# A change to a kernel

A Trainium2 kernel in raw Bass for eight cores. Each change is traced through the code before it is run; then its result is given, and at the end why.

## The inputs

From the reference program:

~~~python
D_MODEL = 1024
BATCH = 4
SEQ = 4096
DEPTH = 1
CHUNK = 64
N_META = 16
Q_BLOCK = 128
D_CONV = 512
CONV_WIDTH = 31
N_HEADS = 8
QK_NOPE = 64
QK_ROPE = 32
V_HEAD = 64
D_ATTN = N_HEADS * V_HEAD
Q_LORA = 384
KV_LORA = 256
ROPE_THETA = 10000.0
D_MIX = D_CONV + D_ATTN
D_IN = 2 * D_CONV + Q_LORA + KV_LORA + QK_ROPE
D_FF = 2816
FFN_CONV_WIDTH = 3
EPS = 1e-6
NEG = -1e30
def setup_inputs(seed: int = 0) -> dict:
    key = jax.random.key(seed)
    ks = jax.random.split(key, 24)
    f32 = jnp.float32
    def nrm(k, shape, scale):
        return jax.random.normal(k, shape, f32) * scale
    def gain(k, shape):
        return 1.0 + 0.02 * jax.random.normal(k, shape, f32)
    L = DEPTH
    return {
        'x': jax.random.normal(ks[0], (BATCH, SEQ, D_MODEL), f32),
        'meta_tokens': nrm(ks[1], (N_META, D_MODEL), 1.0),
        'mix_norm_g': gain(ks[2], (L, D_MODEL)),
        'w_in': nrm(ks[3], (L, D_MODEL, D_IN), D_MODEL ** -0.5),
        'q_norm_g': gain(ks[4], (L, Q_LORA)),
        'w_uq': nrm(ks[5], (L, Q_LORA, N_HEADS * (QK_NOPE + QK_ROPE)), Q_LORA ** -0.5),
        'kv_norm_g': gain(ks[6], (L, KV_LORA)),
        'w_ukv': nrm(ks[7], (L, KV_LORA, N_HEADS * (QK_NOPE + V_HEAD)), KV_LORA ** -0.5),
        'conv_w': nrm(ks[8], (L, CONV_WIDTH, D_CONV), CONV_WIDTH ** -0.5),
        'conv_b': nrm(ks[9], (L, D_CONV), 0.02),
        'conv_ln_g': gain(ks[10], (L, D_CONV)),
        'conv_ln_b': nrm(ks[11], (L, D_CONV), 0.02),
        'conv_out_g': gain(ks[12], (L, D_CONV)),
        'attn_out_g': gain(ks[13], (L, D_ATTN)),
        'w_out': nrm(ks[14], (L, D_MIX, D_MODEL), D_MIX ** -0.5),
        'ffn_norm_g': gain(ks[15], (L, D_MODEL)),
        'w_ffn_up': nrm(ks[16], (L, D_MODEL, 2 * D_FF), D_MODEL ** -0.5),
        'ffn_conv_w': nrm(ks[17], (L, FFN_CONV_WIDTH, 2 * D_FF), FFN_CONV_WIDTH ** -0.5),
        'ffn_conv_b': nrm(ks[18], (L, 2 * D_FF), 0.02),
        'w_ffn_down': nrm(ks[19], (L, D_FF, D_MODEL), D_FF ** -0.5),
        'final_norm_g': gain(ks[20], (D_MODEL,)),
    }
~~~

## The kernel

This version passes the check below. Parts that the changes do not touch are left out, as marked.

~~~python
import numpy as np
import ml_dtypes
from contextlib import ExitStack
import concourse.bass as bass
import concourse.mybir as mybir
from concourse.bass_utils import run_bass_kernel_spmd
F32 = mybir.dt.float32
BF = mybir.dt.bfloat16
AF = mybir.ActivationFunctionType
ALU = mybir.AluOpType
D = 1024
SEG = 512
SEGW = SEG + 2
NQ = 4 * SEGW
HALO = 32
NOWN = 2048
NPRE = 2048
NMETA = 16
NK = NPRE + NMETA + NOWN
KOWN = NPRE + NMETA
EPS = 1e-6
SCALE = 96 ** -0.5
NEGM = -30000.0
V_GOUT = 0
V_CB = 8
V_LG = V_CB + 16
V_LB = V_LG + 16
V_FW = V_LB + 16
V_FB = V_FW + 132
NV = V_FB + 44
class Arena:
    def __init__(self, nc, lo=16512, hi=229344):
        self.nc = nc
        self.lo = lo
        self.hi = hi
        self.n = 0
    def _size(self, shape, dt):
        n = 1
        for x in shape[1:]:
            n *= x
        b = n * (2 if dt == BF else 4)
        return (b + 31) // 32 * 32
    def up(self, name, shape, dt=F32):
        sz = self._size(shape, dt)
        off = self.lo
        self.lo += sz
        assert self.lo <= self.hi, ("SBUF overflow", name, self.lo, self.hi)
        self.n += 1
        return self.nc.alloc_sbuf_tensor_at("%s_%d" % (name, self.n), list(shape), dt, offset=off)
    def down(self, name, shape, dt=F32):
        sz = self._size(shape, dt)
        self.hi -= sz
        assert self.lo <= self.hi, ("SBUF overflow", name, self.lo, self.hi)
        self.n += 1
        return self.nc.alloc_sbuf_tensor_at("%s_%d" % (name, self.n), list(shape), dt, offset=self.hi)
def blocks_of(n, bs=128):
    return [(r, min(bs, n - r)) for r in range(0, n, bs)]
def build():
    nc = bass.Bass("TRN2", target_bir_lowering=False)
    es = ExitStack()
    def dram(name, shape, dt=F32, out=False):
        return nc.dram_tensor(name, list(shape), dt, kind="ExternalOutput" if out else "ExternalInput")
# ... lines 63 to 70 left out
    maskq_d = dram("maskq", [17, NQ], BF)
    ident_d = dram("ident", [128, 128], BF)
    cpat_d = dram("cpat", [128, 164], BF)
    wtab_d = dram("wtab", [128, 16, 36])
# ... lines 75 to 88 left out
    h1_d = nc.dram_tensor("h1_spill", [NOWN, D], F32, kind="Internal")
    A = Arena(nc)
    ident = A.up("ident", [128, 128], BF)
    cpat = A.up("cpat", [128, 164], BF)
    identf = A.up("identf", [128, 128])
# ... lines 94 to 97 left out
    stat1 = A.up("stat1", [128, 34 * 3])
    statu = A.up("statu", [128, 50 * 3])
    statc = A.up("statc", [128, 3, 34])
    statf = A.up("statf", [128, 18 * 3])
# ... lines 102 to 109 left out
    ps = es.enter_context(nc.psum_tensor("ps", [128, 8, 512], F32))
    psb = ps.bitcast(BF)
    mark_persist = A.lo
    ckvnT = A.up("ckvnT", [128, 2, NK], BF)
    mark_krot = A.lo
    krotT = A.up("krotT", [32, NK], BF)
    A.lo = mark_krot
    ropeq = A.up("ropeq", [128, 4, SEGW])
# ... lines 118 to 124 left out
    R = A.up("R", [128, 16, 4, 136], BF)
    def rg(g):
        return g % 4 * 4 + g // 4
    mark_R = A.lo
    T = A.up("T", [128, 16, 36, 32], BF)
# ... lines 130 to 141 left out
    junk = A.up("junk", [128, D], BF)
    junku = A.up("junku", [128, 384], BF)
    nbs = [A.up("nb%d" % i, [128, D], BF) for i in range(2)]
    nTs = [A.up("nT%d" % i, [128, 8, 512], BF) for i in range(3)]
    latkv = [A.up("latkv%d" % i, [128, 256], BF) for i in range(2)]
    latq = [A.up("latq%d" % i, [128, 384], BF) for i in range(2)]
    krot_sb = [A.up("krotsb%d" % i, [128, 32], BF) for i in range(2)]
    rtmp = A.up("rtmp", [128, 4, 16])
    sig_sb = [A.up("sig%d" % i, [128, 512]) for i in range(2)]
# ... lines 151 to 155 left out
    NX = len(xts)
# ... lines 157 to 212 left out
    def sem(name):
        return es.enter_context(nc.semaphore(name))
    def other_block(n):
        return (xp_d, n * 128, 128, "other", n, n * 128, None, n, None)
    def own_block(n):
        return (xw_d, n * 128, 128, "own", n, KOWN + n * 128, n * 128, 17 + n, 1 + n)
# ... lines 219 to 236 left out
    def units_of(b):
        return [n for n in (kv_at.get(b), q_at.get(b)) if n is not None]
    at_block = {(blk[3], blk[4]): b for b, blk in enumerate(B1)}
    NT_SLOT = [0, 1, 2, 1]
    GL = []
# ... lines 242 to 248 left out
    GLU_OF_SEG = [4, 8, 12, 20]
    GLU_OF_HALO = 16
    NWGLU = [4, 6, 7, 9, 10, 12, 13, 15]
    def nT_of(b):
        _, _, nb, kind, n = B1[b][:5]
        if kind == "own":
            return nTs[NT_SLOT[n // 4]][:, :, n % 4 * 128:n % 4 * 128 + nb]
        if kind == "halo":
            return nTs[0][:, :, 0:nb]
        return nTp[n % 2][:, :, 0:nb]
    def nT_readers(b):
        _, _, _, kind, n = B1[b][:5]
        if kind == "other" and n >= 2:
            return units_of(at_block["other", n - 2])[-1] + 1, 0
        if kind == "halo":
            return units_of(at_block["own", 3])[-1] + 1, 4
        if (kind, n) == ("own", 12):
            return units_of(at_block["own", 7])[-1] + 1, 8
        return 0, 0
    def on_dve(b):
        return b < 14 and b % 2 == 1
    def n_dve(b):
        return sum(on_dve(x) for x in range(b))
    def n_act(b):
        return b - n_dve(b)
# ... lines 274 to 297 left out
    s_nTb = sem("nT_copied_dve")
    s_plat = sem("lat_product")
    s_usq = sem("lat_squared")
    s_ume = sem("lat_mean_eps")
    s_urc = sem("lat_rstd")
    s_rope = sem("krot_parts")
    s_lat = sem("lat_normed")
    s_pltr = sem("lat_transposed")
    s_latT = sem("latT_copied")
    s_pglu = sem("glu_product")
    s_sig = sem("glu_sigmoid")
    s_glu = sem("glu_done")
    END1 = [(s_nT, n_act(NB1)), (s_nTb, n_dve(NB1)), (s_latT, NU1), (s_lat, NU1), (s_glu, 20), (s_pltr, NU1), (s_pglu, 20), (s_nb, NB1)]
    CU = [(s, v) for s in range(3) for v in range(4)] + [(3, -1)] + [(3, v) for v in range(4)]
    STAT_AFTER = {5: 0, 9: 1, 12: 2}
    TURN_AFTER = {7: 0, 11: 1, 14: 2}
    s_ysp = sem("conv_squared_pool")
    def on_pool(x):
        return CU[x][1] in (1, 3)
    def squares(x, pool):
        return sum(on_pool(y) == pool for y in range(x + 1))
    def slot_free(s, v):
        return (4 * s + v - 6) // 4 + 1
# ... lines 321 to 342 left out
    def last_conv_unit(s):
        return max(x for x, cu in enumerate(CU) if cu[0] == s)
    def tok_cols(tile, halo, kc, k, r):
        return halo[:, kc, :] if k < 0 else tile[:, kc, k * SEG + r:k * SEG + r + 128]
# ... lines 347 to 354 left out
    def key_unit(pr, c0, eng):
        return ("K", pr, c0, NMETA if c0 == NPRE else SEG, eng)
    def value_unit(pr, i):
        return ("V", pr, v_sets[i], NMETA if i == 4 else 128, "dve")
    def query_unit(h, k):
        return ("Q", h, k, 8 if k < 0 else SEG, "dve")
# ... lines 361 to 384 left out
    def evictions(un):
        return 1 if un[0] in ("V", "S", "N") or (un[0] == "Q" and un[2] < 0) else 2 if un[0] == "K" else 3
# ... lines 387 to 399 left out
    def slot_units(h, k):
        return [x for x in attention_units(h) if x[2] == k]
    def slot_supply(pr, h, k, eng):
        return [key_unit(pr, k * SEG, eng), query_unit(h, k), key_unit(pr, KOWN + k * SEG, eng), value_unit(pr, k), value_unit(pr, 5 + k)]
# ... lines 404 to 457 left out
    NG, NE = len(gidx), len(eidx)
    bank7_before = {u: bank7[i - 1] for i, u in enumerate(bank7) if i >= 1}
    def needed(un):
        _, h, k, grp, first, last = un
        tiles = {(m[0] // SEG * SEG if m[0] < NPRE else NPRE if m[0] == NPRE else KOWN + (m[0] - KOWN) // SEG * SEG) for m in grp}
        us = [supply_of[("K", h // 2, c0)] for c0 in tiles] + [supply_of[("Q", h, k)]]
        return (max([act_at[x] for x in us if x in act_at], default=0), max([kv_at3[x] for x in us if x in kv_at3], default=0),
                max(q_at3[x] for x in us if x in q_at3))
    def needed_values(un):
        return max(kv_at3[supply_of[("V", un[1] // 2, m[2] if un[0] == "H" else m[3])]] for m in un[3])
# ... lines 468 to 482 left out
    NSP = [5, 6, 5]
    NPROD = len(nprod_at)
    DOWN_BANK = [4, 0, 2, 6]
    def up_bank(m):
        return 2 * ((m + 1) % 3)
    UPU = [(j, k) for j in range(22) for k in range(4)]
# ... lines 489 to 524 left out
    def sp_phases(e, s, n0, count):
        if n0 == 0:
            e.wait_ge(s_glu, GLU_OF_SEG[s])
        for n in range(n0, n0 + count):
            f, gm = n // 4, n % 4
            e.dma_start(R[f * 32:f * 32 + 32, 4 * gm:4 * gm + 4, s, 8:136], uT[gm * 32:gm * 32 + 32, :, s, f, :]).then_inc(s_rel[s], 16)
    def sp_program(e):
        e.dma_start(xts[0][:], xp_d.ap()[0:128, :]).then_inc(s_x[0], 16)
        e.dma_start(gin[:], gin_d.ap()).then_inc(s_gin, 16)
        e.dma_start(ident[:], ident_d.ap()).then_inc(s_ident, 16)
        for b, (src, row, nb, kind, n, kcol, wcol, ck, cq) in enumerate(B1):
            if b >= NX:
                e.wait_ge(s_nb, b - NX + 1)
            if b >= 1:
                e.dma_start(xts[b % NX][:nb], src.ap()[row:row + nb, :]).then_inc(s_x[b % NX], 16)
            if b == 2:
                e.dma_start(gkv[:], gkv_d.ap()).then_inc(s_gains, 16)
# ... lines 542 to 562 left out
        for i in range(4):
            e.dma_start(KTs[i][64:96, :], krotT[:, :]).then_inc(s_msk, 16)
            for (r0, r1) in ((0, 16), (16, 17)):
                e.dma_start(KTs[i][96 + r0:96 + r1, :], maskk_d.ap()[r0:r1, :]).then_inc(s_msk, 16)
# ... lines 567 to 627 left out
    def pool_root(e, s):
        e.wait_ge(s_var, s + 1 if s < 3 else 5)
        if s == 3:
            e.tensor_tensor(lnh[:, 8:12], lnh[:, 4:8], mhalf[0:4, 0:1].broadcast_to([4, 4]), ALU.pow).then_inc(s_lrh, 1)
            e.wait_ge(s_lrh, 1)
        e.tensor_tensor(lns[:, 8:12], lns[:, 4:8], mhalf[:, 0:1].broadcast_to([128, 4]), ALU.pow).then_inc(s_lrs, 1)
        e.wait_ge(s_lrs, s + 1)
    def pool_program(e):
# ... lines 636 to 639 left out
        for t in range(STEPS1):
            b = t - 6
            if 0 <= b < NB1:
                nb = B1[b][2]
                for n in units_of(b):
                    e.wait_ge(s_usq, n + 1)
                    e.tensor_scalar(statu[:nb, 3 * n + 1:3 * n + 2], statu[:nb, 3 * n:3 * n + 1], EPS, None, ALU.add).then_inc(s_ume, 1)
                    e.wait_ge(s_ume, n + 1)
                    e.tensor_tensor(statu[:nb, 3 * n + 2:3 * n + 3], statu[:nb, 3 * n + 1:3 * n + 2], mhalf[:nb, 0:1], ALU.pow).then_inc(s_urc, 1)
            b = t - 1
            if 0 <= b < NB1:
# ... lines 651 to 686 left out
        for u in sorted(list(q_at3) + [s_at[s] - 10.5 for s in s_at] + [s_at[3] + 2.5, min(gidx) + 0.25]):
# ... lines 688 to 711 left out
            QT = QTs[h % 4]
# ... lines 713 to 733 left out
            e.wait_ge(s, v)
        for t in range(NF1 + 4):
            n = t
            if n < NF1:
                nb = F1B[n][2]
                e.wait_ge(s_oms, n + 1)
                e.tensor_tensor(statc[:nb, 2, 17 + n:18 + n], statc[:nb, 1, 17 + n:18 + n], mhalf[:nb, 0:1], ALU.pow).then_inc(s_orstd, 1)
            n = t - 3
            if 0 <= n < NF1:
                nb = F1B[n][2]
                e.wait_ge(s_hms, n + 1)
                e.tensor_tensor(statf[:nb, 3 * n + 2:3 * n + 3], statf[:nb, 3 * n + 1:3 * n + 2], mhalf[:nb, 0:1], ALU.pow).then_inc(s_hrc, 1)
        for m in range(88):
            j, k = UPU[m]
            if k == 0:
                if j == 0:
                    e.wait_ge(s_pmix, 2 * NF1)
                    for i in range(3):
                        e.wait_ge(s_spill[i], 64 * NSP[i])
                    e.wait_ge(s_pn2, NF1)
                    e.wait_ge(s_hsq, NF1)
                e.dma_start(wdn[:, j, :], wdn_d.ap()[:, j, :], max_dma_last_dim=8192).then_inc(s_wdn, 16)
            e.wait_ge(s_sg, m + 1)
            e.wait_ge(s_tap, 4 * m + 4)
            e.tensor_tensor(actT[:, j, k, 0:SEG - 2], sgs[m % 2][:, 0:SEG - 2], accs[m % 3][1][:, 2:SEG], ALU.mult).then_inc(s_act, 1)
            if k == 3 and j + 4 < 22:
                e.wait_ge(s_pux, j + 1)
                e.dma_start(wups[j % 4][:], wup_d.ap()[j + 4], max_dma_last_dim=8192).then_inc(s_wup[j % 4], 16)
        for n in range(16):
            e.wait_ge(s_dms, n + 1)
            e.tensor_tensor(statd[:, 3 * n + 2:3 * n + 3], statd[:, 3 * n + 1:3 * n + 2], mhalf[:, 0:1], ALU.pow).then_inc(s_drc, 1)
    def pe_stage1(e):
        e.wait_ge(s_ident, 16)
        glu_at = {gl[5]: m for m, gl in enumerate(GL)}
        for t in range(STEPS1):
            b = t - 7
            if 0 <= b < NB1:
                nb = B1[b][2]
                for n in units_of(b):
                    _, kind, k = U1[n]
                    tb = 2 + n % 2
                    e.wait_ge(s_lat, n + 1)
                    if n >= 2:
                        e.wait_ge(s_latT, n - 1)
                    if kind == "kv":
                        e.transpose(psb[:, tb, 0:nb], latkv[k % 2][:nb, 0:128], ident[:nb, :nb])
                        e.transpose(psb[:, tb, 128:128 + nb], latkv[k % 2][:nb, 128:256], ident[:nb, :nb])
                        e.transpose(psb[0:32, tb, 256:256 + nb], krot_sb[k % 2][:nb, 0:32], ident[:nb, :nb]).then_inc(s_pltr, 1)
                    else:
                        e.transpose(psb[:, tb, 0:nb], latq[k % 2][:nb, 0:128], ident[:nb, :nb])
                        e.transpose(psb[:, tb, 128:128 + nb], latq[k % 2][:nb, 128:256], ident[:nb, :nb])
                        e.transpose(psb[:, tb, 256:256 + nb], latq[k % 2][:nb, 256:384], ident[:nb, :nb]).then_inc(s_pltr, 1)
            if t in glu_at:
                m = glu_at[t]
                nT, last, i, k, ntok, _ = GL[m]
                e.wait_ge(s_nT, n_act(last + 1))
                e.wait_ge(s_nTb, n_dve(last + 1))
                if m == 0:
                    e.wait_ge(s_wglu, 128)
                if m >= 1:
                    e.wait_ge(s_glu, m)
                for kc in range(8):
                    e.matmul(ps[:, 6, 0:ntok], win[:, kc, i * 128:(i + 1) * 128], nT[:, kc, 0:ntok], start=(kc == 0), stop=(kc == 7))
                for kc in range(8):
                    mm = e.matmul(ps[:, 7, 0:ntok], win[:, kc, 512 + i * 128:512 + (i + 1) * 128], nT[:, kc, 0:ntok], start=(kc == 0), stop=(kc == 7))
                mm.then_inc(s_pglu, 1)
                if m >= 17:
                    pe_conv_unit(e, m - 17)
            b = t - 5
            if 0 <= b < NB1:
                nb, nT = B1[b][2], nT_of(b)
                if b == 0:
                    e.wait_ge(s_wkv, 16)
                if on_dve(b):
                    e.wait_ge(s_nTb, n_dve(b + 1))
                else:
                    e.wait_ge(s_nT, n_act(b + 1))
                for n in units_of(b):
                    _, kind, k = U1[n]
                    bank = 4 + n % 2
                    if n >= 2:
                        e.wait_ge(s_lat, n - 1)
                    if kind == "q" and k == 0:
                        e.wait_ge(s_wq, 16)
                    lo, w = (1408, 288) if kind == "kv" else (1024, 384)
                    for kc in range(8):
                        mm = e.matmul(ps[:nb, bank, 0:w], nT[:, kc, :], win[:, kc, lo:lo + w], start=(kc == 0), stop=(kc == 7))
                    mm.then_inc(s_plat, 1)
            b = t - 3
            if 0 <= b < NB1:
                nb = B1[b][2]
                e.wait_ge(s_nb, b + 1)
                if b >= 2:
                    if on_dve(b - 2):
                        e.wait_ge(s_nTb, n_dve(b - 1))
                    else:
                        e.wait_ge(s_nT, n_act(b - 1))
                for kc in range(8):
                    mm = e.transpose(psb[:, b % 2, kc * 128:kc * 128 + nb], nbs[b % 2][:nb, kc * 128:(kc + 1) * 128], ident[:nb, :nb])
                mm.then_inc(s_ptr, 1)
    def pe_conv_unit(e, x):
        s, v = CU[x]
        if x == 0:
            e.wait_ge(s_nT, n_act(NB1))
            e.wait_ge(s_nTb, n_dve(NB1))
            e.wait_ge(s_relh, 16 * 16)
        if x == 2:
            e.wait_ge(s_latT, NU1)
        if x == 4:
            e.wait_ge(s_lat, NU1)
        if v == 0:
            e.wait_ge(s_rel[s], 16 * 16)
        if s == 0:
            e.wait_ge(s_T, 4 * v + 4)
        if x >= 5:
            e.wait_ge(s_y, x - 4)
        if v < 0:
            for g in range(16):
                for m in range(1, 9):
                    mm = e.matmul(ps[:, x % 5, g * 4:g * 4 + 4], T[:, g, 4 * m:4 * m + 4, :].rearrange("p a b -> p (a b)"), R[:, rg(g), :, m - 1],
                                  start=(g == 0 and m == 1), stop=(m == 8), skip_group_check=True)
        else:
            for gi in range(4):
                g = 4 * v + gi
                for m in range(9):
                    mm = e.matmul(ps[:, x % 5, gi * 128:gi * 128 + 128], T[:, g, 4 * m:4 * m + 4, :].rearrange("p a b -> p (a b)"), R[:, rg(g), s, m:m + 128],
                                  start=(gi == 0 and m == 0), stop=(m == 8), skip_group_check=True)
        mm.then_inc(s_pcv, 1)
    def pe_stats(e, s):
        x = last_conv_unit(s)
        e.wait_ge(s_ybf, x + 1)
        e.wait_ge(s_ysq, squares(x, False))
        e.wait_ge(s_ysp, squares(x, True))
        if s >= 1:
            e.wait_ge(s_wm, s)
            e.wait_ge(s_var, s)
        for (c0, full, halo) in ((0, ybf, ybh), (4, ysq, ysh)):
            for g in range(16):
                mm = e.matmul(ps[:, 6, c0:c0 + 4], full[:, (4 * s + g // 4) % 6, g % 4, :], phase_mean, start=(c0 == 0 and g == 0), stop=(g == 15), skip_group_check=True)
            if s == 3:
                for g in range(16):
                    mm = e.matmul(ps[0:4, 6, 8 + c0:12 + c0], halo[:, g, :], phase_mean, start=False, stop=(g == 15), skip_group_check=True)
        mm.then_inc(s_pstat, 1)
    def pe_turn(e, s):
        e.wait_ge(s_wm, s + 1 if s < 3 else 5)
        e.wait_ge(s_wr, s + 1)
        e.wait_ge(s_idf, 1)
        for z in range(2):
            mm = e.transpose(ps[:, 7, 132 * z:132 * z + 128], wide[:, z, :], identf[:])
            if s == 3:
                mm = e.transpose(ps[:, 7, 132 * z + 128:132 * z + 132], wideh[:, z, :], identf[0:4, 0:4])
        return mm
    def pe_stage2(e):
        for x in range(3, 17):
            pe_conv_unit(e, x)
            if x in STAT_AFTER:
                if x == 5:
                    e.wait_ge(s_cpat, 16)
                    e.wait_ge(s_plat, NU1)
                    e.wait_ge(s_glu, 20)
                pe_stats(e, STAT_AFTER[x])
# ... lines 895 to 899 left out
    def pe_attention(e):
# ... lines 901 to 903 left out
        for t in range(len(U3) + 4):
            u = t
            if u in nprod_at:
                un = U3[u]
                if u in slot:
                    r = slot[u]
                    bank = 2 * (r % 3)
                    if r >= 3:
                        v = slot_user[r - 3]
# ... lines 913 to 916 left out
                else:
                    bank = 7
                    if u not in bank7_before:
                        e.wait_ge(s_mr, 3)
# ... lines 921 to 926 left out
                if un[0] == "K":
                    _, pr, c0, n, eng = un
                    for kc in range(2):
                        mm = e.matmul(ps[:, bank, 0:n], wk[:, kc, pr * 128:(pr + 1) * 128], ckvnT[:, kc, c0:c0 + n], start=(kc == 0), stop=(kc == 1))
                    mm.then_inc(s_prod, 1)
                elif un[0] == "V":
                    _, pr, vs, nk, eng = un
                    for i, bi in enumerate(vs):
                        for kc in range(2):
                            mm = e.matmul(ps[:nk, bank, i * 128:(i + 1) * 128], ckvnT[:, kc, v_cols[bi]:v_cols[bi] + nk], wv[:, kc, pr * 128:(pr + 1) * 128],
                                          start=(i == 0 and kc == 0), stop=(kc == 1), skip_group_check=True)
                    mm.then_inc(s_prod, 1)
# ... lines 939 to 949 left out
                else:
                    _, h, k, n, eng = un
                    for kc in range(3):
                        qin = cqnH[:, kc, :] if k < 0 else cqnT[:, kc, k * SEG:(k + 1) * SEG]
                        mm = e.matmul(ps[:, bank, 0:n], wuq[:, kc, h, :], qin, start=(kc == 0), stop=(kc == 2))
                    mm.then_inc(s_prod, 1)
            elif u in gidx:
# ... lines 957 to 968 left out
                KT, QT = KTs[h % 4], QTs[h % 4]
# ... lines 970 to 1019 left out
    def pe_mix(e):
# ... lines 1021 to 1023 left out
        for t in range(NF1 + 4):
            n = t
            if n < NF1:
# ... lines 1027 to 1029 left out
                for i in range(4):
                    src = ohal[:, i * 128:(i + 1) * 128] if n == 0 else otok[:, n - 1, i * 128:(i + 1) * 128]
                    mm = e.transpose(psb[:, 7, i * 128:i * 128 + nb], src, ident[:nb, :nb])
                mm.then_inc(s_potr, 1)
            n = t - 2
# ... lines 1035 to 1048 left out
            if 0 <= n < NF1:
# ... lines 1050 to 1053 left out
                for kc in range(8):
                    mm = e.transpose(psb[:, 6, kc * 128:kc * 128 + nb], n2s[n % 2][:nb, kc * 128:(kc + 1) * 128], ident[:nb, :nb])
                mm.then_inc(s_pn2, 1)
            if t >= NF1 + 1:
                pe_up_unit(e, t - NF1 - 1)
    def pe_up(e):
        for m in range(3, 88):
            pe_up_unit(e, m)
# ... lines 1062 to 1074 left out
                    mm = e.matmul(ps[:, b0 + z, :], wups[j % 4][:, kc, z * 128:(z + 1) * 128], nT2[:, kc, k, 0:SEG], start=(kc == 0), stop=(kc == 7))
            mm.then_inc(s_pup, 1)
            if k == 3:
                for z in range(2):
                    for kc in range(8):
                        mm = e.matmul(ps[:, 6 + z, j * 16:(j + 1) * 16], wups[j % 4][:, kc, z * 128:(z + 1) * 128], nT2[:, kc, :, SEG - 2:SEG + 2],
                                      start=(j == 0 and kc == 0), stop=(kc == 7), skip_group_check=True)
                mm.then_inc(s_pux, 1)
    def pe_down(e):
        e.wait_ge(s_wdn, 16 * 22)
        for n in range(16):
            b0 = DOWN_BANK[n % 4]
            if n % 4 == 0:
                e.wait_ge(s_act, 85 + n // 4)
            if n == 3:
                e.wait_ge(s_ext, 13)
            if n < 3:
                e.wait_ge(s_tap, 4 * (86 + n))
            if n >= 4:
                e.wait_ge(s_dadd, 2 * (n - 3))
            k, r = n // 4, (n % 4) * 128
            for half in range(2):
                for j in range(22):
                    mm = e.matmul(ps[:, b0 + half, :], actT[:, j, k, r:r + 128], wdn[:, j, half * 512:(half + 1) * 512], start=(j == 0), stop=(j == 21))
                if n == 15 or half == 1:
                    mm.then_inc(s_pdn, 1)
    def pe_program(e):
        pe_stage1(e)
        pe_stage2(e)
        pe_attention(e)
        pe_mix(e)
        pe_up(e)
        pe_down(e)
    def act_stage1(e):
        glu_at = {gl[5] + 1: m for m, gl in enumerate(GL)}
        for t in range(STEPS1):
            b = t - 8
            if 0 <= b < NB1:
                nb, kcol, wcol = B1[b][2], B1[b][5], B1[b][6]
                for n in units_of(b):
                    tb = 2 + n % 2
                    e.wait_ge(s_pltr, n + 1)
                    if U1[n][1] == "kv":
                        src = psb[:, tb, 0:256].rearrange("p (k t) -> p k t", k=2)[:, :, 0:nb]
                        e.activation(ckvnT[:, :, kcol:kcol + nb], src, AF.Copy)
                        e.activation(krotT[0:32, kcol:kcol + nb], psb[0:32, tb, 256:256 + nb], AF.Copy).then_inc(s_latT, 1)
                    else:
                        if wcol == -1:
                            src = psb[:, tb, 0:384].rearrange("p (k f s n) -> p k s f n", k=3, f=4, s=4)[:, :, :, 2:4, 7]
                            e.activation(cqnH[:].rearrange("p k (s t) -> p k s t", s=4), src, AF.Copy).then_inc(s_latT, 1)
                        else:
                            src = psb[:, tb, 0:384].rearrange("p (k t) -> p k t", k=3)
                            e.activation(cqnT[:, :, wcol:wcol + nb], src, AF.Copy).then_inc(s_latT, 1)
            if t in glu_at:
                m = glu_at[t]
                ntok = GL[m][4]
                e.wait_ge(s_pglu, m + 1)
                if m >= 2:
                    e.wait_ge(s_glu, m - 1)
                e.activation(sig_sb[m % 2][:, 0:ntok], ps[:, 7, 0:ntok], AF.Sigmoid).then_inc(s_sig, 1)
            b = t - 6
            if 0 <= b < NB1:
                nb = B1[b][2]
                for n in units_of(b):
                    w = 256 if U1[n][1] == "kv" else 384
                    e.wait_ge(s_plat, n + 1)
                    if n >= 1:
                        e.wait_ge(s_usq, n)
                    e.activation(junku[:nb, 0:w], ps[:nb, 4 + n % 2, 0:w], AF.Square, scale=w ** -0.5, accum_out=statu[:nb, 3 * n + 0:3 * n + 1]).then_inc(s_usq, 1)
            b = t - 4
            if 0 <= b < NB1 and not on_dve(b):
                nb = B1[b][2]
                e.wait_ge(s_ptr, b + 1)
                lat_done, glu_done = nT_readers(b)
                if lat_done:
                    e.wait_ge(s_plat, lat_done)
                if glu_done:
                    e.wait_ge(s_pglu, glu_done)
                src = psb[:, b % 2, :].rearrange("p (k t) -> p k t", k=8)[:, :, 0:nb]
                e.activation(nT_of(b), src, AF.Copy).then_inc(s_nT, 1)
            b = t - 1
            if 0 <= b < NB1:
                nb = B1[b][2]
                e.wait_ge(s_x[b % NX], 16 * (b // NX + 1))
                if b >= 1:
                    e.wait_ge(s_xsq, b)
                e.activation(junk[:nb], xts[b % NX][:nb], AF.Square, scale=D ** -0.5, accum_out=stat1[:nb, 3 * b + 0:3 * b + 1]).then_inc(s_xsq, 1)
    def act_square_unit(e, x):
        s, v = CU[x]
        if v >= 0 and 4 * s + v >= 6:
            e.wait_ge(s_pstat, slot_free(s, v))
        e.wait_ge(s_y, x + 1)
        if v < 0:
            e.activation(ysh[:], ys[s][:, :, 128:132], AF.Square).then_inc(s_ysq, 1)
        else:
            e.activation(ysq[:, (4 * s + v) % 6, :, :], ys[s][:, 4 * v:4 * v + 4, 0:128], AF.Square).then_inc(s_ysq, 1)
    def act_swish(e, s):
        for g in range(16):
            if g % 8 == 0:
                e.wait_ge(s_t2, 2 * s + g // 8 + 1)
            e.activation(R[:, rg(g), s, 8:136], ys[s][:, g, 0:128], AF.Silu, bias=vecs[:, V_LB + g:V_LB + g + 1],
                         scale=vecs[:, V_LG + g:V_LG + g + 1]).then_inc(s_sw, 1)
        if s == 3:
            e.wait_ge(s_hz, 2)
            e.activation(swHp[:], ys[s][:, :, 128:132], AF.Silu).then_inc(s_swh, 1)
    def act_stage2(e):
        for (s, v) in END1:
            e.wait_ge(s, v)
        e.wait_ge(s_vecs, 16)
# ... lines 1184 to 1194 left out
    def act_attention(e):
        for u, un in enumerate(U3):
# ... lines 1197 to 1200 left out
            if u in act_at:
                _, pr, c0, n, eng = un
                e.wait_ge(s_prod, nprod_at[u])
                for i in range(2):
                    ev = e.activation(KTs[2 * pr % 4 + i][0:64, c0:c0 + n], ps[64 * i:64 * i + 64, 2 * (slot[u] % 3), 0:n], AF.Copy)
                ev.then_inc(s_pact, 1)
                continue
# ... lines 1208 to 1213 left out
            if kind == "H":
                if h >= 1:
                    e.wait_ge(s_pv, pv_halo[h - 1])
                e.activation(PTh[:].rearrange("p b c -> p (b c)")[:, 0:232], ps[:, b0, 0:232], AF.Exp, scale=SCALE).then_inc(s_exp, 1)
            else:
                w = grp[-1][5] + SEG - grp[-1][4]
                nk = max(m[1] for m in grp)
                if g >= 3:
                    e.wait_ge(s_pv, g - 2)
                e.activation(PTs[g % 3][:nk, 0:w], ps[:nk, b0:b0 + 2, :].rearrange("p b c -> p (b c)")[:, 0:w], AF.Exp, scale=SCALE).then_inc(s_exp, 1)
    def act_mix(e):
        for (s, v) in END3:
            e.wait_ge(s, v)
        for t in range(NF1 + 4):
            n = t
            if n < NF1:
                nb = F1B[n][2]
                src = ohal[:, :] if n == 0 else otok[:, n - 1, :]
                if n >= 1:
                    e.wait_ge(s_osq, n)
                e.activation(junko[:nb], src, AF.Square, scale=512 ** -0.5, accum_out=statc[:nb, 0, 17 + n:18 + n]).then_inc(s_osq, 1)
                e.wait_ge(s_osq, n + 1)
                e.activation(statc[:nb, 1, 17 + n:18 + n], statc[:nb, 0, 17 + n:18 + n], AF.Identity, bias=EPS).then_inc(s_oms, 1)
            n = t - 4
            if 0 <= n < NF1:
                nb = F1B[n][2]
                e.wait_ge(s_pn2, n + 1)
                src = psb[:, 6, :].rearrange("p (k t) -> p k t", k=8)
                k, r, nb = F1B[n]
                if n == 0:
                    for hh in range(2):
                        n8 = src[:, 4 * hh:4 * hh + 4, 0:8].rearrange("p h (k c) -> p h k c", c=2)
                        if hh == 0:
                            e.activation(nT2[:, 0:4, :, 0:2], n8, AF.Copy)
                        else:
                            e.activation(nT2[:, 4:8, :, 0:2], n8, AF.Copy).then_inc(s_nT2, 1)
                else:
                    for hh in range(2):
                        ev = e.activation(nT2[:, 4 * hh:4 * hh + 4, k, 2 + r:2 + r + 128].rearrange("c k (n f) -> c k f n", f=4),
                                          src[:, 4 * hh:4 * hh + 4, 0:128].rearrange("c k (f n) -> c k f n", f=4), AF.Copy)
                    ev.then_inc(s_nT2, 1)
            n = t - 2
            if 0 <= n < NF1:
                nb = F1B[n][2]
                e.wait_ge(s_h, 4 * n + 4)
                e.activation(junk5[:nb], h1s[n % 3][:nb], AF.Square, accum_out=statf[:nb, 3 * n:3 * n + 1]).then_inc(s_hsq, 1)
                e.wait_ge(s_hsq, n + 1)
                e.activation(statf[:nb, 3 * n + 1:3 * n + 2], statf[:nb, 3 * n:3 * n + 1], AF.Identity, bias=EPS, scale=1.0 / D).then_inc(s_hms, 1)
    def act_up(e):
        e.wait_ge(s_pmix, 2 * NF1)
        for t in range(88 + 3):
            m = t - 1
            if 0 <= m < 88:
# ... lines 1267 to 1270 left out
                for z in range(2):
                    cc = j + 22 * z
                    e.activation(accs[m % 3][z][:], ps[:, up_bank(m) + z, :], AF.Identity,
                                 bias=vecs[:, V_FB + cc:V_FB + cc + 1], scale=vecs[:, V_FW + cc * 3 + 2:V_FW + cc * 3 + 3]).then_inc(s_acc, 1)
            m = t - 2
            if 0 <= m < 88:
# ... lines 1277 to 1282 left out
    def act_down(e):
        for n in range(15):
            e.wait_ge(s_dadd, 2 * n + 2)
            e.activation(junk6[:], h1r[n % 3][:], AF.Square, accum_out=statd[:, 3 * n:3 * n + 1]).then_inc(s_dsq, 1)
            e.wait_ge(s_dsq, n + 1)
            e.activation(statd[:, 3 * n + 1:3 * n + 2], statd[:, 3 * n:3 * n + 1], AF.Identity, bias=EPS, scale=1.0 / D).then_inc(s_dms, 1)
        e.wait_ge(s_dadd, 31)
        e.activation(junk6[:, 0:512], h1r[0][:, 0:512], AF.Square, accum_out=statd[:, 48:49]).then_inc(s_dsq, 1)
        e.wait_ge(s_dsq, 16)
        e.activation(statd[:, 49:50], statd[:, 48:49], AF.Identity, bias=EPS, scale=1.0 / D).then_inc(s_dhalf, 1)
        e.wait_ge(s_dadd, 32)
        e.activation(junk6[:, 512:1024], h1r[0][:, 512:1024], AF.Square, accum_out=statd[:, 45:46]).then_inc(s_dsq, 1)
        e.wait_ge(s_dsq, 17)
        e.wait_ge(s_dhalf, 1)
        e.activation(statd[:, 46:47], statd[:, 45:46], AF.Identity, bias=statd[:, 49:50], scale=1.0 / D).then_inc(s_dms, 1)
    def act_program(e):
        act_stage1(e)
        act_stage2(e)
        act_attention(e)
        act_mix(e)
        act_up(e)
        act_down(e)
    def dve_stage1(e):
        e.wait_ge(s_ident, 16)
        e.tensor_copy(identf[:], ident[:]).then_inc(s_idf, 1)
        glu_at = {gl[5] + 1: m for m, gl in enumerate(GL)}
        for t in range(STEPS1):
            if t in glu_at:
                m = glu_at[t]
                _, _, i, k, ntok, _ = GL[m]
                e.wait_ge(s_sig, m + 1)
                if k < 0:
                    e.tensor_tensor(uTh[:, :, i, :, :].rearrange("c f s n -> c f (s n)"), ps[:, 6, 0:128].rearrange("c (f x) -> c f x", f=4),
                                    sig_sb[m % 2][:, 0:128].rearrange("c (f x) -> c f x", f=4), ALU.mult).then_inc(s_glu, 1)
                else:
                    e.tensor_tensor(uT[:, i, k, :, :].rearrange("c f (r n) -> c r f n", r=4),
                                    ps[:, 6, 0:512].rearrange("c (r f n) -> c r f n", r=4, f=4),
                                    sig_sb[m % 2][:, 0:512].rearrange("c (r f n) -> c r f n", r=4, f=4), ALU.mult).then_inc(s_glu, 1)
            b = t - 6
            if 0 <= b < NB1:
                nb, ck, cq = B1[b][2], B1[b][7], B1[b][8]
                for n in units_of(b):
                    _, kind, k = U1[n]
                    bank = 4 + n % 2
                    if n == 0:
                        e.wait_ge(s_gains, 16 * 2)
                    e.wait_ge(s_urc, n + 1)
                    if kind == "kv":
                        if k >= 2:
                            e.wait_ge(s_pltr, kv_order[k - 2] + 1)
                        x1 = ps[:nb, bank, 256:272]
                        x2 = ps[:nb, bank, 272:288]
                        cos = csk[:nb, ck, 0:16]
                        sin = csk[:nb, ck, 16:32]
                        kr = krot_sb[k % 2]
                        e.tensor_tensor(rtmp[:nb, 0, :], x1, cos, ALU.mult).then_inc(s_rope, 1)
                        e.tensor_tensor(rtmp[:nb, 1, :], x2, sin, ALU.mult).then_inc(s_rope, 1)
                        e.wait_ge(s_rope, 6 * k + 2)
                        e.tensor_tensor(kr[:nb, 0:16], rtmp[:nb, 0, :], rtmp[:nb, 1, :], ALU.subtract).then_inc(s_rope, 1)
                        e.tensor_tensor(rtmp[:nb, 2, :], x2, cos, ALU.mult).then_inc(s_rope, 1)
                        e.tensor_tensor(rtmp[:nb, 3, :], x1, sin, ALU.mult).then_inc(s_rope, 1)
                        e.wait_ge(s_rope, 6 * k + 5)
                        e.tensor_tensor(kr[:nb, 16:32], rtmp[:nb, 2, :], rtmp[:nb, 3, :], ALU.add).then_inc(s_rope, 1)
                        e.scalar_tensor_tensor(latkv[k % 2][:nb, 0:256], ps[:nb, bank, 0:256], statu[:nb, 3 * n + 2:3 * n + 3], gkv[:nb], ALU.mult, ALU.mult).then_inc(s_lat, 1)
                    else:
                        if k == 0:
                            e.wait_ge(s_gq, 16)
                        if k >= 2:
                            e.wait_ge(s_pltr, q_order[k - 2] + 1)
                        e.scalar_tensor_tensor(latq[k % 2][:nb, 0:384], ps[:nb, bank, 0:384], statu[:nb, 3 * n + 2:3 * n + 3], gq[:nb], ALU.mult, ALU.mult).then_inc(s_lat, 1)
            b = t - 4
            if 0 <= b < NB1 and on_dve(b):
                nb = B1[b][2]
                e.wait_ge(s_ptr, b + 1)
                src = psb[:, b % 2, :].rearrange("p (k t) -> p k t", k=8)[:, :, 0:nb]
                e.tensor_copy(nT_of(b), src).then_inc(s_nTb, 1)
            b = t - 2
            if 0 <= b < NB1:
                nb = B1[b][2]
                if b == 0:
                    e.wait_ge(s_gin, 16)
                e.wait_ge(s_xrc, b + 1)
                if b >= 2:
                    e.wait_ge(s_ptr, b - 1)
                e.scalar_tensor_tensor(nbs[b % 2][:nb], xts[b % NX][:nb], stat1[:nb, 3 * b + 2:3 * b + 3], gin[:nb], ALU.mult, ALU.mult).then_inc(s_nb, 1)
            if t == 19:
                e.wait_ge(s_wtab, 16)
                e.wait_ge(s_cpat, 16)
            if t == 36:
                e.wait_ge(s_plat, units_of(at_block["other", 16])[-1] + 1)
            if 19 <= t < 33 or t in (36, 37):
                g = t - 19 if t < 33 else t - 22
                e.tensor_tensor(T[:, g, :, :], chan_eye.unsqueeze(1).broadcast_to([128, 36, 32]),
                                wtab[:, g, :].unsqueeze(2).broadcast_to([128, 36, 32]), ALU.mult).then_inc(s_T, 1)
    def dve_variance(e, s):
        e.wait_ge(s_pstat, s + 1)
        if s >= 1:
            e.wait_ge(s_pex, s)
            e.wait_ge(s_lrs, s)
        if s == 3:
            e.tensor_copy(wideh[:, 0, :].rearrange("p (f c) -> p f c", c=32), ps[0:4, 6, 8:12].unsqueeze(2).broadcast_to([4, 4, 32])).then_inc(s_wm, 1)
            e.wait_ge(s_wm, 4)
            e.tensor_tensor(lnh[:, 0:4], ps[0:4, 6, 8:12], wideh[:, 0, 0:128:32], ALU.mult).then_inc(s_v1, 1)
            e.wait_ge(s_v1, 4)
            e.scalar_tensor_tensor(lnh[:, 4:8], ps[0:4, 6, 12:16], EPS, lnh[:, 0:4], ALU.add, ALU.subtract).then_inc(s_var, 1)
        e.tensor_copy(wide[:, 0, :].rearrange("p (f c) -> p f c", c=32), ps[:, 6, 0:4].unsqueeze(2).broadcast_to([128, 4, 32])).then_inc(s_wm, 1)
        e.wait_ge(s_wm, s + 1 if s < 3 else 5)
        e.tensor_tensor(lns[:, 0:4], ps[:, 6, 0:4], wide[:, 0, 0:128:32], ALU.mult).then_inc(s_v1, 1)
        e.wait_ge(s_v1, s + 1 if s < 3 else 5)
        e.scalar_tensor_tensor(lns[:, 4:8], ps[:, 6, 4:8], EPS, lns[:, 0:4], ALU.add, ALU.subtract).then_inc(s_var, 1)
    def dve_widen(e, s):
        e.wait_ge(s_lrs, s + 1)
        if s == 3:
            e.wait_ge(s_lrh, 1)
            e.tensor_copy(wideh[:, 1, :].rearrange("p (f c) -> p f c", c=32), lnh[:, 8:12].unsqueeze(2).broadcast_to([4, 4, 32]))
        e.tensor_copy(wide[:, 1, :].rearrange("p (f c) -> p f c", c=32), lns[:, 8:12].unsqueeze(2).broadcast_to([128, 4, 32])).then_inc(s_wr, 1)
    def dve_turned(e, s):
        w = 132 if s == 3 else 128
        if s >= 1:
            e.wait_ge(s_t1, 2 * s)
            e.wait_ge(s_t2, 2 * s)
        return e.tensor_copy(mr[:, :, 0:w], ps[:, 7, 0:264].rearrange("p (z n) -> p z n", z=2)[:, :, 0:w])
    def dve_centre(e, s):
        w = 132 if s == 3 else 128
        if s < 3:
            e.wait_ge(s_mr, s + 1)
        e.wait_ge(s_ysq, squares(last_conv_unit(s), False))
        e.wait_ge(s_ysp, squares(last_conv_unit(s), True))
        e.wait_ge(s_ybf, last_conv_unit(s) + 1)
        for hf in range(2):
            y = ys[s][:, 8 * hf:8 * hf + 8, 0:w]
            e.tensor_tensor(y, y, mr[:, 0, 0:w].unsqueeze(1).broadcast_to([128, 8, w]), ALU.subtract).then_inc(s_t1, 1)
    def dve_scale(e, s, hf):
        w = 132 if s == 3 else 128
        if hf == 0:
            e.wait_ge(s_t1, 2 * s + 2)
        y = ys[s][:, 8 * hf:8 * hf + 8, 0:w]
        e.tensor_tensor(y, y, mr[:, 1, 0:w].unsqueeze(1).broadcast_to([128, 8, w]), ALU.mult).then_inc(s_t2, 1)
    def dve_halo_gain(e):
        yh = ys[3][:, :, 128:132]
        e.wait_ge(s_t2, 8)
        e.tensor_tensor(yh, yh, vecs[:, V_LG:V_LG + 16].unsqueeze(2).broadcast_to([128, 16, 4]), ALU.mult).then_inc(s_hz, 1)
        e.wait_ge(s_hz, 1)
        e.tensor_tensor(yh, yh, vecs[:, V_LB:V_LB + 16].unsqueeze(2).broadcast_to([128, 16, 4]), ALU.add).then_inc(s_hz, 1)
# ... lines 1427 to 1454 left out
    def dve_attention(e):
# ... lines 1456 to 1459 left out
        for t in range(len(U3) + 5):
# ... lines 1461 to 1472 left out
            if u in eidx:
                _, h, k = U3[u]
                n = eidx[u]
                bank = 6
                if n == 0:
                    e.wait_ge(s_pstat, 4)
# ... lines 1479 to 1483 left out
                if k < 0:
                    e.reciprocal(rd[0:8, 0:1], ps[0:8, bank, 64:65]).then_inc(s_orc, 1)
                    e.wait_ge(s_orc, n + 1)
                    e.tensor_scalar(ohal[:, h * 64:(h + 1) * 64], ps[0:8, bank, 0:64], rd[0:8, 0:1], None, ALU.mult).then_inc(s_omul, 1)
                else:
                    pv = ps[:, bank, 0:260].rearrange("p (q d) -> p q d", q=4)
                    e.reciprocal(rd[:, :], pv[:, :, 64]).then_inc(s_orc, 1)
                    e.wait_ge(s_orc, n + 1)
                    e.tensor_tensor(otok[:, 4 * k:4 * k + 4, h * 64:(h + 1) * 64], pv[:, :, 0:64], rd[:, :].unsqueeze(2).broadcast_to([128, 4, 64]), ALU.mult).then_inc(s_omul, 1)
            u = t - 1
            if u in kv_at3 or u in q_at3:
# ... lines 1495 to 1518 left out
                else:
# ... lines 1520 to 1522 left out
                    QT = QTs[h % 4]
# ... lines 1524 to 1535 left out
    def dve_mix(e):
# ... lines 1537 to 1540 left out
        for t in range(NF1 + 4):
            n = t
            if n < NF1:
                nb = F1B[n][2]
                e.wait_ge(s_potr, n + 1)
                if n >= 3:
                    e.wait_ge(s_pmix, 2 * (n - 2))
                e.tensor_copy(oTs[n % 3][:, :, 0:nb], psb[:, 7, 0:512].rearrange("p (i t) -> p i t", i=4)[:, :, 0:nb]).then_inc(s_oT, 1)
            n = t - 2
            if 0 <= n < NF1:
# ... lines 1551 to 1570 left out
    def dve_up(e):
        for t in range(88 + 3):
            m = t - 1
            if 0 <= m < 88:
                j, k = UPU[m]
                for z in range(2):
                    cc = j + 22 * z
                    ac = accs[m % 3][z][:, 2:SEG]
                    bank = up_bank(m) + z
                    e.wait_ge(s_acc, 2 * m + z + 1)
                    e.scalar_tensor_tensor(ac, ps[:, bank, 1:SEG - 1], vecs[:, V_FW + cc * 3 + 1:V_FW + cc * 3 + 2], ac, ALU.mult, ALU.add).then_inc(s_tap, 1)
                    e.wait_ge(s_tap, 4 * m + 2 * z + 1)
                    e.scalar_tensor_tensor(ac, ps[:, bank, 0:SEG - 2], vecs[:, V_FW + cc * 3:V_FW + cc * 3 + 1], ac, ALU.mult, ALU.add).then_inc(s_tap, 1)
        e.wait_ge(s_pux, 22)
        for z in range(2):
# ... lines 1586 to 1623 left out
    def dve_program(e):
        dve_stage1(e)
        dve_stage2(e)
        dve_attention(e)
        dve_mix(e)
        dve_up(e)
        dve_down(e)
# ... lines 1631 to 1638 left out
def _rows(v, n):
    return np.ascontiguousarray(np.asarray(v, np.float32).reshape(n, 128).T)
ORDER = np.arange(512).reshape(4, 32, 4).transpose(0, 2, 1).reshape(512)
HORDER = np.arange(32).reshape(8, 4).T
def _prep_shared(inp):
    f = lambda a: np.asarray(a, np.float32)
    sh = {}
    sh["meta"] = np.ascontiguousarray(f(inp["meta_tokens"]))
    sh["ident"] = np.eye(128, dtype=np.float32).astype(ml_dtypes.bfloat16)
    vecs = np.zeros((128, NV), np.float32)
    gout = np.concatenate([f(inp["conv_out_g"])[0], f(inp["attn_out_g"])[0]])
    vecs[:, V_GOUT:V_GOUT + 8] = _rows(gout, 8)
    phased = lambda v: np.tile(np.asarray(v, np.float32).reshape(16, 32).T, (4, 1))
# ... lines 1652 to 1664 left out
    cpat[:, 0:32] = np.tile(np.eye(32), (4, 1))
# ... lines 1666 to 1692 left out
    lk = np.tile(ORDER, 4) // 64
# ... lines 1694 to 1700 left out
def _cs_table(pos, nblk_rows):
    inv = 1.0 / (10000.0 ** (np.arange(0, 32, 2, dtype=np.float32) / np.float32(32)))
    inv = inv.astype(np.float32)
    out = np.zeros((128, len(pos), 32), np.float32)
    for b, p in enumerate(pos):
        ang = (np.asarray(p, np.float32)[:, None] * inv[None, :]).astype(np.float32)
        out[:len(p), b, 0:16] = np.cos(ang)
        out[:len(p), b, 16:32] = np.sin(ang)
    return out
# ... lines 1710 to 1743 left out
def core_slice(exp, c):
    b, p = c // 2, c % 2
    return np.concatenate([exp[b, (2 * k + p) * 512:(2 * k + p + 1) * 512] for k in range(4)], axis=0)
_NC_CACHE = {}
# ... lines 1748 to 1766 left out
~~~

## The check

Each version is built for the chip and then run in the instruction-level simulator with its race detector on. The run must end, and the outputs must be finite and agree with the reference within bounds. A version can fail by a data race, a semaphore race, a deadlock, NaN or inf, wrong values, a read of memory that it has not written, or a refusal by the build. The simulator fills memory that was never written with NaN and refuses most reads of bytes that still belong to an earlier tile. The race detector takes semaphore waits and drains, with what follows from them, as order. Queue order serves between TensorE's matmuls and transposes, except in the row-tile case below; on another engine it does not order a compute instruction's write after an earlier compute instruction's read, whatever the distance. It also counts as data races, when nothing orders them, two engines on one PSUM bank and 32-partition quadrant, reads included; two matmuls from different row tiles of one tiling mode into one bank and quadrant; and two Pool instructions in which different Q7 cores both read or both write the same 16 partitions, the cores being counted from each operand's start partition. A wait on an engine's compute instruction covers its earlier compute instructions. Most reads of SBUF or PSUM bytes last written under another tensor's name are refused, padding included.

## Change 1, to the kernel above

~~~diff
--- before.py
+++ after.py
@@ -771,18 +771,18 @@
                 nb = B1[b][2]
                 for n in units_of(b):
                     _, kind, k = U1[n]
-                    tb = 2 + n % 2
+                    tb = 512 * (n % 2)
                     e.wait_ge(s_lat, n + 1)
                     if n >= 2:
                         e.wait_ge(s_latT, n - 1)
                     if kind == "kv":
-                        e.transpose(psb[:, tb, 0:nb], latkv[k % 2][:nb, 0:128], ident[:nb, :nb])
-                        e.transpose(psb[:, tb, 128:128 + nb], latkv[k % 2][:nb, 128:256], ident[:nb, :nb])
-                        e.transpose(psb[0:32, tb, 256:256 + nb], krot_sb[k % 2][:nb, 0:32], ident[:nb, :nb]).then_inc(s_pltr, 1)
+                        e.transpose(psb[:, 2, tb:tb + nb], latkv[k % 2][:nb, 0:128], ident[:nb, :nb])
+                        e.transpose(psb[:, 2, tb + 128:tb + 128 + nb], latkv[k % 2][:nb, 128:256], ident[:nb, :nb])
+                        e.transpose(psb[0:32, 2, tb + 256:tb + 256 + nb], krot_sb[k % 2][:nb, 0:32], ident[:nb, :nb]).then_inc(s_pltr, 1)
                     else:
-                        e.transpose(psb[:, tb, 0:nb], latq[k % 2][:nb, 0:128], ident[:nb, :nb])
-                        e.transpose(psb[:, tb, 128:128 + nb], latq[k % 2][:nb, 128:256], ident[:nb, :nb])
-                        e.transpose(psb[:, tb, 256:256 + nb], latq[k % 2][:nb, 256:384], ident[:nb, :nb]).then_inc(s_pltr, 1)
+                        e.transpose(psb[:, 2, tb:tb + nb], latq[k % 2][:nb, 0:128], ident[:nb, :nb])
+                        e.transpose(psb[:, 2, tb + 128:tb + 128 + nb], latq[k % 2][:nb, 128:256], ident[:nb, :nb])
+                        e.transpose(psb[:, 2, tb + 256:tb + 256 + nb], latq[k % 2][:nb, 256:384], ident[:nb, :nb]).then_inc(s_pltr, 1)
             if t in glu_at:
                 m = glu_at[t]
                 nT, last, i, k, ntok, _ = GL[m]
@@ -810,9 +810,9 @@
                     e.wait_ge(s_nT, n_act(b + 1))
                 for n in units_of(b):
                     _, kind, k = U1[n]
-                    bank = 4 + n % 2
-                    if n >= 2:
-                        e.wait_ge(s_lat, n - 1)
+                    bank = 3 + n % 3
+                    if n >= 3:
+                        e.wait_ge(s_lat, n - 2)
                     if kind == "q" and k == 0:
                         e.wait_ge(s_wq, 16)
                     lo, w = (1408, 288) if kind == "kv" else (1024, 384)
@@ -839,7 +839,7 @@
             e.wait_ge(s_relh, 16 * 16)
         if x == 2:
             e.wait_ge(s_latT, NU1)
-        if x == 4:
+        if x == 3:
             e.wait_ge(s_lat, NU1)
         if v == 0:
             e.wait_ge(s_rel[s], 16 * 16)
@@ -1112,18 +1112,18 @@
             if 0 <= b < NB1:
                 nb, kcol, wcol = B1[b][2], B1[b][5], B1[b][6]
                 for n in units_of(b):
-                    tb = 2 + n % 2
+                    tb = 512 * (n % 2)
                     e.wait_ge(s_pltr, n + 1)
                     if U1[n][1] == "kv":
-                        src = psb[:, tb, 0:256].rearrange("p (k t) -> p k t", k=2)[:, :, 0:nb]
+                        src = psb[:, 2, tb:tb + 256].rearrange("p (k t) -> p k t", k=2)[:, :, 0:nb]
                         e.activation(ckvnT[:, :, kcol:kcol + nb], src, AF.Copy)
-                        e.activation(krotT[0:32, kcol:kcol + nb], psb[0:32, tb, 256:256 + nb], AF.Copy).then_inc(s_latT, 1)
+                        e.activation(krotT[0:32, kcol:kcol + nb], psb[0:32, 2, tb + 256:tb + 256 + nb], AF.Copy).then_inc(s_latT, 1)
                     else:
                         if wcol == -1:
-                            src = psb[:, tb, 0:384].rearrange("p (k f s n) -> p k s f n", k=3, f=4, s=4)[:, :, :, 2:4, 7]
+                            src = psb[:, 2, tb:tb + 384].rearrange("p (k f s n) -> p k s f n", k=3, f=4, s=4)[:, :, :, 2:4, 7]
                             e.activation(cqnH[:].rearrange("p k (s t) -> p k s t", s=4), src, AF.Copy).then_inc(s_latT, 1)
                         else:
-                            src = psb[:, tb, 0:384].rearrange("p (k t) -> p k t", k=3)
+                            src = psb[:, 2, tb:tb + 384].rearrange("p (k t) -> p k t", k=3)
                             e.activation(cqnT[:, :, wcol:wcol + nb], src, AF.Copy).then_inc(s_latT, 1)
             if t in glu_at:
                 m = glu_at[t]
@@ -1140,7 +1140,7 @@
                     e.wait_ge(s_plat, n + 1)
                     if n >= 1:
                         e.wait_ge(s_usq, n)
-                    e.activation(junku[:nb, 0:w], ps[:nb, 4 + n % 2, 0:w], AF.Square, scale=w ** -0.5, accum_out=statu[:nb, 3 * n + 0:3 * n + 1]).then_inc(s_usq, 1)
+                    e.activation(junku[:nb, 0:w], ps[:nb, 3 + n % 3, 0:w], AF.Square, scale=w ** -0.5, accum_out=statu[:nb, 3 * n + 0:3 * n + 1]).then_inc(s_usq, 1)
             b = t - 4
             if 0 <= b < NB1 and not on_dve(b):
                 nb = B1[b][2]
@@ -1323,10 +1323,10 @@
                 nb, ck, cq = B1[b][2], B1[b][7], B1[b][8]
                 for n in units_of(b):
                     _, kind, k = U1[n]
-                    bank = 4 + n % 2
+                    bank = 3 + n % 3
                     if n == 0:
                         e.wait_ge(s_gains, 16 * 2)
-                    e.wait_ge(s_urc, n + 1)
+                    e.wait_ge(s_plat, n + 1)
                     if kind == "kv":
                         if k >= 2:
                             e.wait_ge(s_pltr, kv_order[k - 2] + 1)
@@ -1343,12 +1343,14 @@
                         e.tensor_tensor(rtmp[:nb, 3, :], x1, sin, ALU.mult).then_inc(s_rope, 1)
                         e.wait_ge(s_rope, 6 * k + 5)
                         e.tensor_tensor(kr[:nb, 16:32], rtmp[:nb, 2, :], rtmp[:nb, 3, :], ALU.add).then_inc(s_rope, 1)
+                        e.wait_ge(s_urc, n + 1)
                         e.scalar_tensor_tensor(latkv[k % 2][:nb, 0:256], ps[:nb, bank, 0:256], statu[:nb, 3 * n + 2:3 * n + 3], gkv[:nb], ALU.mult, ALU.mult).then_inc(s_lat, 1)
                     else:
                         if k == 0:
                             e.wait_ge(s_gq, 16)
                         if k >= 2:
                             e.wait_ge(s_pltr, q_order[k - 2] + 1)
+                        e.wait_ge(s_urc, n + 1)
                         e.scalar_tensor_tensor(latq[k % 2][:nb, 0:384], ps[:nb, bank, 0:384], statu[:nb, 3 * n + 2:3 * n + 3], gq[:nb], ALU.mult, ALU.mult).then_inc(s_lat, 1)
             b = t - 4
             if 0 <= b < NB1 and on_dve(b):
~~~

### Trace

1. The hunks, in order.
- pe_stage1, latent transposes: bank `2 + n % 2` becomes bank 2 alone, with the half chosen by `tb = 512 * (n % 2)`. Touches psb bank 2; the waits on s_lat and s_latT stay.
- pe_stage1, latent products: bank `4 + n % 2` becomes `3 + n % 3` (banks 3, 4, 5), and the reuse wait goes from `n >= 2: s_lat, n - 1` to `n >= 3: s_lat, n - 2`.
- pe_conv_unit: the s_lat wait moves from x == 4 to x == 3.
- act_stage1, copies out of the transposes: reads follow to bank 2 with `tb`. Touches ckvnT, krotT, cqnH, cqnT.
- act_stage1, Square: reads bank `3 + n % 3`.
- dve_stage1: bank `3 + n % 3`; the wait at the top of a unit becomes s_plat n+1, and s_urc n+1 moves to just before the scalar_tensor_tensor, in both branches.

2. Shapes and bounds. psb is the bf16 view of `[128, 8, 512]` F32, so a bank holds 1024 elements. The upper half starts at 512, and its widest use ends at 512 + 384 = 896. The lower half ends at 384. Bytes are disjoint and every start is aligned. Transposes of bf16 write unit-step runs of nb elements; the offsets 512, 640 and 768 are even. A transpose may clear the bank's written bits, but nothing accumulates in bank 2 during these steps. Addresses therefore close.

3. Order of PE against ACT on bank 2. PE for unit n has `e.wait_ge(s_lat, n + 1)` and, for n >= 2, `e.wait_ge(s_latT, n - 1)`. The latter says that the copies of units 0..n-2 are finished. ACT's copy of unit n-1 starts after `e.wait_ge(s_pltr, n)`.
- n = 0: PE writes columns 0.. of bank 2, and s_pltr becomes 1.
- n = 1: PE writes 512.. of bank 2 after s_lat 2, with no s_latT wait at all. ACT's copy of unit 0 needs only s_pltr 1.
- n = 2: PE waits s_latT 1, so the copy of unit 0 is done; the copy of unit 1 need not be.
- Last, n = NU1-1: s_latT NU1-2 again leaves one copy open.
The question is whether some other chain puts copy n-1 before transpose n.

4. Follow s_lat n+1 backwards: DVE's scalar_tensor_tensor waits s_urc n+1, Pool waits s_usq n+1, which is ACT's Square of unit n, in ACT step b(n)+6. ACT's copy of unit n-1 stands in step b(n-1)+8. Where units n-1 and n come from the same or neighbouring blocks, that is later than the Square of n in ACT's own program, so s_lat says nothing about the copy. PE's nT waits reach, before its step t, block t-6, copied in ACT step t-2, while the copy of block t-8 is in ACT step t. The glu wait names m, a product already consumed, and act_stage1 places sigmoids at glu step + 1, after the copies of that step. No chain is found. Before the change the two touched banks 2 and 3; now PE writes and ACT reads bank 2 on quadrants 0 to 3 unordered. The Trainium skill's page on PSUM says a collision is per bank and quadrant, disjoint columns included. This is a PSUM bank conflict, resting on neighbouring blocks having neighbouring units; the table B1 is partly left out.

5. Product banks. Unit n writes bank 3 + n%3. At n = 0, 1, 2 banks 3, 4, 5 are fresh; at n = 3, s_lat 1 means unit 0's final DVE read is done. That read followed s_urc 1, hence Square 0, and DVE's rope reads precede it with the wait on s_rope covering the earlier ones. At n = 10 the bank is 4 and s_lat 8 covers units 0..7, the previous user being 7. Reuse is closed by `e.wait_ge(s_lat, n - 2)`. Bank 3 no longer holds transposes, since all four moved to bank 2.

6. Convolution banks. x%5 gives x = 2 bank 2, x = 3 bank 3, x = 4 bank 4. Bank 2's last reader is a copy, closed by `x == 2: s_latT, NU1`. Bank 3's last reader is a latent unit, closed by `x == 3: s_lat, NU1`; x = 4 follows in PE order. Bank 5 is not among the conv banks. Nothing is lost here.

7. DVE against ACT on the product bank. DVE now does `e.wait_ge(s_plat, n + 1)` and, in the kv branch, reads `x1 = ps[:nb, bank, 256:272]` and `x2` in four multiplies before `e.wait_ge(s_urc, n + 1)`. ACT, after the same `e.wait_ge(s_plat, n + 1)`, runs Square over `ps[:nb, 3 + n % 3, 0:w]`. Both are released by the product's increment, and with n = 0 both read bank 3 on the same quadrants. Is one ordered after the other? The old top-of-unit s_urc wait made DVE follow Pool, which follows s_usq, which is the Square. That link now comes only after the multiplies. For n = 0 in the printed code, DVE waits s_gains and s_plat 1 first; neither depends on the Square. ACT's waits before Square 0 are s_plat 1 only, and nothing from DVE's rope. So the two reads are unordered. Disjoint columns do not help: the skill's PSUM page counts reads against reads on one bank × quadrant as a collision, and the check includes reads. The same recurs for every kv unit.

8. Could the race be hidden because s_gains delays DVE? That is a DMA timing, not an order, and serves only n = 0; for later kv units no such wait is present.

9. DVE's rtmp under the earlier start. Rows 0 and 1 of unit k+1 are written after `s_rope, 6k+5`, which covers the subtraction at 6k+3. Rows 2 and 3 are written after `s_rope, 6(k+1)+2`, which covers the addition at 6k+6. krot_sb and latkv reuse is closed by `s_pltr, kv_order[k - 2] + 1`. The late s_urc still precedes the read of statu.

10. Deadlock: the DVE wait on s_plat is weaker than s_urc, and PE's reuse waits are looser by one unit with three banks. No new cycle is formed. The values would be right if timing kept the engines apart.

11. Forecast: two bank conflicts. The one in step 7, DVE's rope multiplies against ACT's Square in the same bank from the first kv unit on, needs no unseen line beyond that unit existing, and comes earliest in the run. The one in step 4, transpose n against copy n-1 in bank 2, follows. Both are reported as a data race.

Verdict before the run: it fails with a data race (chance of passing: 3 in 100).

### Result

The version failed with a data race.

~~~text
PsumBankConflict: PSUM bank conflict (core 0): DVE READ(ps) and the earlier Activation READ(ps) both use PSUM bank 3, partitions 0-31, and nothing orders them: the earlier instruction is Activation instruction #7 and engine DVE is only synchronized with Activation instructions through #5.
Prior Instruction I-12684 : ACT Activation out=[dt.bfloat16@junku_38_80_set:[[384, 128], [1, 256]], dt.float32@statu_6_48_set:[[150, 128], [1, 1]]] in=[dt.float32@ps_set+1536:[[4096, 128], [1, 256]], 0, 0.0625, 0] func=ActivationFunctionType.Square  update:S[lat_squared]++1
Current Instruction I-15190 : DVE TensorTensor out=[dt.float32@rtmp_50_92_set:[[64, 128], [1, 16]]] in=[dt.float32@ps_set+1792:[[4096, 128], [1, 16]], dt.float32@csk_32_74_set:[[1056, 128], [1, 16]]] op=AluOpType.mult  update:S[krot_parts]++1
~~~

## Trying a fix

Step 7 of the trace found this fault: DVE's rope product I-15190 and Activation's Square I-12684 read PSUM bank 3, partitions 0-31, both released by `s_plat`. DVE must follow `s_usq` instead, without waiting for Pool. Step 4's bank 2 overlap between transposes and copies also needs closing.

~~~diff
--- before.py
+++ after.py
@@ -774,6 +774,6 @@
                     tb = 512 * (n % 2)
                     e.wait_ge(s_lat, n + 1)
-                    if n >= 2:
-                        e.wait_ge(s_latT, n - 1)
+                    if n >= 1 and n == units_of(b)[0]:
+                        e.wait_ge(s_latT, n)
                     if kind == "kv":
                         e.transpose(psb[:, 2, tb:tb + nb], latkv[k % 2][:nb, 0:128], ident[:nb, :nb])
@@ -1114,5 +1114,5 @@
                 for n in units_of(b):
                     tb = 512 * (n % 2)
-                    e.wait_ge(s_pltr, n + 1)
+                    e.wait_ge(s_pltr, units_of(b)[-1] + 1)
                     if U1[n][1] == "kv":
                         src = psb[:, 2, tb:tb + 256].rearrange("p (k t) -> p k t", k=2)[:, :, 0:nb]
@@ -1327,5 +1327,5 @@
                     if n == 0:
                         e.wait_ge(s_gains, 16 * 2)
-                    e.wait_ge(s_plat, n + 1)
+                    e.wait_ge(s_usq, n + 1)
                     if kind == "kv":
                         if k >= 2:
~~~

Each Square now precedes DVE's reads, while `s_urc` still guards the scale. A block's one or two units fill bank 2 before ACT copies either, and the next block's transposes wait for every earlier copy. ACT step b+7 copies block b-1 with releases from PE steps up to b+6, so no cycle appears. The stricter `s_latT` wait could still deadlock through the left-out block or GLU schedule; that risk is small. Chance of passing: 88 in 100.

The patched version passed the check.

The run confirms that the patched version passes; it was not run on a chip. The patch cures the fault and gives up the rope's overlap with the Square and bank 2's overlap of transposes with copies. The `s_usq` hunk was not run without the two bank 2 hunks, so step 4's conflict is not proven. The deadlock argument rests partly on the left-out block and GLU schedule.

## Why change 1 failed

The rule comes from the check and from the Trainium skill's PSUM page: two engines may not use one bank and quadrant unordered, two reads and disjoint columns included. Before the change, the chain s_usq, s_ume, s_urc placed DVE's rope multiplies after the Square.

A chip would be harmed when the reads overlap: the page measures a ScalarE read against a VectorE read raising `PSUM_COLLISION`, mostly with wrong data.

The trace in hindsight. The forecast of a data race was right; step 7 decided it, naming the pair and the removed s_usq link.

Step 5 is false in "all four moved to bank 2": the hunk moves six transposes, three in each branch; four is the number of ACT source reads.

Step 7 is false in "ACT's waits before Square 0 are s_plat 1 only": ACT's queue has earlier waits on s_x, s_xsq and s_ptr. None follows DVE's rope multiplies, so the finding holds.

The result settles step 8's doubt: s_gains gives no order. Step 4's bank 2 conflict was never reported by a run, and it rests on the partly unprinted B1. The patched version closes it block by block, but its pass does not show that the conflict was there. In the kernel before the change, `tb = 2 + n % 2` gives neighbouring units separate banks.

Step 4 is also too wide in "block t-6, copied in ACT step t-2": `on_dve` gives the odd blocks below 14 to DVE, and PE then waits for s_nTb. That DVE copy, in DVE step t-2, does not follow ACT's copy of block t-8 either, so the step's finding is unchanged.

To carry over. When a wait at the top of a unit is moved down or weakened, check which other engine's access to the same PSUM bank and quadrant it was ordering, reads of disjoint columns included.
